# Start-up transposes interleaved with the first projection; weight splits for the last output chunk and the second up-projection step moved earlier

A Trainium2 kernel in raw Bass, reviewed for correctness before it was run.

## The reference

~~~python
import math
import jax, jax.numpy as jnp
from jax import lax
import numpy as np
D_MODEL = 1024
BATCH = 1
SEQ = 512
DEPTH = 1
N_MIXERS = 2
N_ATTN_LAYERS = (DEPTH + N_MIXERS - 1) // N_MIXERS
N_SSM_LAYERS = DEPTH // N_MIXERS
DILATION_PAIRS = ((128, 1), (512, 4), (2048, 16))
N_GROUPS = len(DILATION_PAIRS)
HEADS_PER_GROUP = 8
HEAD_DIM = 128
ROPE_THETA = 10000.0
ATTN_IN_WIDTH = N_GROUPS * 3 * HEADS_PER_GROUP * HEAD_DIM
ATTN_OUT_WIDTH = HEADS_PER_GROUP * HEAD_DIM
D_SSM = D_MODEL
SSM_GROUP_CH = 16
SSM_GROUPS = D_SSM // SSM_GROUP_CH
SSM_STATE = 64
D_FF = 2816
CONV_WIDTH = 3
DEEPNORM_ALPHA = (2.0 * DEPTH) ** 0.25
DEEPNORM_BETA = (8.0 * DEPTH) ** -0.25
LN_EPS = 1e-5
NEG_INF = -1e30
kernel_name = "hybrid_dilated_attn_s5_convffn_deepnorm"
def layer_norm(x, g, b):
    xf = x.astype(jnp.float32)
    mu = jnp.mean(xf, axis=-1, keepdims=True)
    var = jnp.mean(jnp.square(xf - mu), axis=-1, keepdims=True)
    y = (xf - mu) * lax.rsqrt(var + LN_EPS) * g.astype(jnp.float32) + b.astype(jnp.float32)
    return y.astype(x.dtype)
def rotary(t, cos, sin):
    t1, t2 = jnp.split(t, 2, axis=-1)
    return jnp.concatenate([t1 * cos - t2 * sin, t2 * cos + t1 * sin], axis=-1)
def dilated_window_group(q, k, v, window, dilation):
    B_, S_, H, E = q.shape
    steps = window // dilation
    blk = steps
    chunk = dilation * blk
    s_pad = -(-S_ // chunk) * chunk
    nb = s_pad // chunk
    L = s_pad // dilation
    def to_blocks(t):
        t = jnp.pad(t, ((0, 0), (0, s_pad - S_), (0, 0), (0, 0)))
        t = t.reshape(B_, L, dilation, H, E).transpose(0, 2, 1, 3, 4)
        return t.reshape(B_, dilation, nb, blk, H, E)
    def with_prev(t):
        prev = jnp.pad(t[:, :, :-1], ((0, 0), (0, 0), (1, 0), (0, 0), (0, 0), (0, 0)))
        return jnp.concatenate([prev, t], axis=3)
    qb = to_blocks(q)
    kk = with_prev(to_blocks(k))
    vv = with_prev(to_blocks(v))
    scores = jnp.einsum('bdnqhe,bdnkhe->bdnhqk', qb, kk,
                        preferred_element_type=jnp.float32)
    qi = jnp.arange(blk)[:, None]
    kj = jnp.arange(2 * blk)[None, :]
    rel = qi + blk - kj
    band = (rel >= 0) & (rel <= steps)
    first = (jnp.arange(nb)[:, None, None] == 0) & (kj[None] < blk)
    valid = (band[None] & ~first)[None, None, :, None]
    scores = jnp.where(valid, scores, NEG_INF)
    m = jnp.max(scores, axis=-1, keepdims=True)
    p = jnp.exp(scores - m)
    l = jnp.sum(p, axis=-1, keepdims=True)
    o = jnp.einsum('bdnhqk,bdnkhe->bdnqhe', p, vv.astype(jnp.float32))
    o = o / l.transpose(0, 1, 2, 4, 3, 5)
    lse = (m + jnp.log(l))[..., 0].transpose(0, 1, 2, 4, 3)
    o = o.reshape(B_, dilation, L, H, E).transpose(0, 2, 1, 3, 4).reshape(B_, s_pad, H, E)[:, :S_]
    lse = lse.reshape(B_, dilation, L, H).transpose(0, 2, 1, 3).reshape(B_, s_pad, H)[:, :S_]
    return o, lse
def dilated_attention(h, w_in, w_out):
    B_, S_, _ = h.shape
    qkv = (h @ w_in).reshape(B_, S_, N_GROUPS, 3, HEADS_PER_GROUP, HEAD_DIM)
    pos = jnp.arange(S_, dtype=jnp.float32)
    inv_freq = ROPE_THETA ** (-jnp.arange(0, HEAD_DIM, 2, dtype=jnp.float32) / HEAD_DIM)
    ang = pos[:, None] * inv_freq[None, :]
    cos = jnp.cos(ang)[None, :, None, None, :].astype(h.dtype)
    sin = jnp.sin(ang)[None, :, None, None, :].astype(h.dtype)
    q = rotary(qkv[:, :, :, 0], cos, sin) * (HEAD_DIM ** -0.5)
    k = rotary(qkv[:, :, :, 1], cos, sin)
    v = qkv[:, :, :, 2]
    outs, lses = [], []
    for g, (window, dilation) in enumerate(DILATION_PAIRS):
        o, lse = dilated_window_group(q[:, :, g], k[:, :, g], v[:, :, g], window, dilation)
        outs.append(o)
        lses.append(lse)
    w = jax.nn.softmax(jnp.stack(lses, axis=0), axis=0)
    o = jnp.sum(w[..., None] * jnp.stack(outs, axis=0), axis=0)
    return o.reshape(B_, S_, ATTN_OUT_WIDTH).astype(h.dtype) @ w_out
def _ssm_combine(e1, e2):
    a1r, a1i, b1r, b1i = e1
    a2r, a2i, b2r, b2i = e2
    return (a2r * a1r - a2i * a1i,
            a2r * a1i + a2i * a1r,
            a2r * b1r - a2i * b1i + b2r,
            a2r * b1i + a2i * b1r + b2i)
def s5_mixer(h, w_in, a_re, a_im, log_dt, b_re, b_im, c_re, c_im, d_skip, w_glu, b_glu, w_out):
    f32 = jnp.float32
    B_, S_, _ = h.shape
    u = (h @ w_in).astype(f32)
    ug = u.reshape(B_, S_, SSM_GROUPS, SSM_GROUP_CH)
    a_re = a_re.astype(f32)
    a_im = a_im.astype(f32)
    dt = jnp.exp(log_dt.astype(f32))[:, None]
    mag = jnp.exp(a_re * dt)
    lam_re = mag * jnp.cos(a_im * dt)
    lam_im = mag * jnp.sin(a_im * dt)
    nr, ni = lam_re - 1.0, lam_im
    den = a_re * a_re + a_im * a_im
    coef_re = ((nr * a_re + ni * a_im) / den)[..., None]
    coef_im = ((ni * a_re - nr * a_im) / den)[..., None]
    b_re = b_re.astype(f32)
    b_im = b_im.astype(f32)
    bb_re = coef_re * b_re - coef_im * b_im
    bb_im = coef_re * b_im + coef_im * b_re
    bu_re = jnp.einsum('bsgc,gnc->bsgn', ug, bb_re)
    bu_im = jnp.einsum('bsgc,gnc->bsgn', ug, bb_im)
    lr = jnp.broadcast_to(lam_re, (1, S_, SSM_GROUPS, SSM_STATE))
    li = jnp.broadcast_to(lam_im, (1, S_, SSM_GROUPS, SSM_STATE))
    _, _, xr, xi = lax.associative_scan(_ssm_combine, (lr, li, bu_re, bu_im), axis=1)
    y = (jnp.einsum('bsgn,gcn->bsgc', xr, c_re.astype(f32))
         - jnp.einsum('bsgn,gcn->bsgc', xi, c_im.astype(f32)))
    y = y.reshape(B_, S_, D_SSM) + d_skip.astype(f32) * u
    z = jax.nn.gelu(y)
    z = z * jax.nn.sigmoid(z @ w_glu.astype(f32) + b_glu.astype(f32))
    return z.astype(h.dtype) @ w_out
def conv_ffn(h, w_up, conv_w, conv_b, w_down):
    S_ = h.shape[1]
    gate, val = jnp.split(h @ w_up, 2, axis=-1)
    gp = jnp.pad(gate, ((0, 0), (CONV_WIDTH - 1, 0), (0, 0)))
    conv = conv_b
    for t in range(CONV_WIDTH):
        conv = conv + conv_w[t] * gp[:, t:t + S_]
    return (jax.nn.silu(conv) * val) @ w_down
def setup_inputs(seed: int = 0) -> dict:
    key = jax.random.key(seed)
    ks = jax.random.split(key, 20)
    f32 = jnp.float32
    def nrm(k, shape, scale):
        return jax.random.normal(k, shape, f32) * scale
    nA, nB = N_ATTN_LAYERS, N_SSM_LAYERS
    G, N, C = SSM_GROUPS, SSM_STATE, SSM_GROUP_CH
    n_idx = jnp.arange(N, dtype=f32)
    return {
        "x": nrm(ks[0], (BATCH, SEQ, D_MODEL), 1.0),
        "attn_w_in": nrm(ks[1], (nA, D_MODEL, ATTN_IN_WIDTH), D_MODEL ** -0.5),
        "attn_w_out": nrm(ks[2], (nA, ATTN_OUT_WIDTH, D_MODEL), ATTN_OUT_WIDTH ** -0.5 * DEEPNORM_BETA),
        "ssm_w_in": nrm(ks[3], (nB, D_MODEL, D_SSM), D_MODEL ** -0.5),
        "ssm_a_re": -0.5 + nrm(ks[4], (nB, G, N), 0.01),
        "ssm_a_im": jnp.tile((math.pi * n_idx)[None, None, :], (nB, G, 1)),
        "ssm_log_dt": jax.random.uniform(ks[5], (nB, G), f32, math.log(1e-3), math.log(1e-1)),
        "ssm_b_re": nrm(ks[6], (nB, G, N, C), (2.0 * C) ** -0.5),
        "ssm_b_im": nrm(ks[7], (nB, G, N, C), (2.0 * C) ** -0.5),
        "ssm_c_re": nrm(ks[8], (nB, G, C, N), N ** -0.5),
        "ssm_c_im": nrm(ks[9], (nB, G, C, N), N ** -0.5),
        "ssm_d": nrm(ks[10], (nB, D_SSM), 1.0),
        "ssm_w_glu": nrm(ks[11], (nB, D_SSM, D_SSM), D_SSM ** -0.5),
        "ssm_b_glu": nrm(ks[12], (nB, D_SSM), 0.02),
        "ssm_w_out": nrm(ks[13], (nB, D_SSM, D_MODEL), D_SSM ** -0.5 * DEEPNORM_BETA),
        "ffn_w_up": nrm(ks[14], (DEPTH, D_MODEL, 2 * D_FF), D_MODEL ** -0.5),
        "ffn_conv_w": nrm(ks[15], (DEPTH, CONV_WIDTH, D_FF), CONV_WIDTH ** -0.5),
        "ffn_conv_b": nrm(ks[16], (DEPTH, D_FF), 0.02),
        "ffn_w_down": nrm(ks[17], (DEPTH, D_FF, D_MODEL), D_FF ** -0.5 * DEEPNORM_BETA),
        "ln_g": 1.0 + nrm(ks[18], (DEPTH, 2, D_MODEL), 0.02),
        "ln_b": nrm(ks[19], (DEPTH, 2, D_MODEL), 0.02),
    }
def reference(x, attn_w_in, attn_w_out, ssm_w_in, ssm_a_re, ssm_a_im, ssm_log_dt,
              ssm_b_re, ssm_b_im, ssm_c_re, ssm_c_im, ssm_d, ssm_w_glu, ssm_b_glu,
              ssm_w_out, ffn_w_up, ffn_conv_w, ffn_conv_b, ffn_w_down, ln_g, ln_b):
    for i in range(DEPTH):
        j = i // N_MIXERS
        if i % N_MIXERS == 0:
            y = dilated_attention(x, attn_w_in[j], attn_w_out[j])
        else:
            y = s5_mixer(x, ssm_w_in[j], ssm_a_re[j], ssm_a_im[j], ssm_log_dt[j],
                         ssm_b_re[j], ssm_b_im[j], ssm_c_re[j], ssm_c_im[j], ssm_d[j],
                         ssm_w_glu[j], ssm_b_glu[j], ssm_w_out[j])
        x = layer_norm(DEEPNORM_ALPHA * x + y, ln_g[i, 0], ln_b[i, 0])
        f = conv_ffn(x, ffn_w_up[i], ffn_conv_w[i], ffn_conv_b[i], ffn_w_down[i])
        x = layer_norm(DEEPNORM_ALPHA * x + f, ln_g[i, 1], ln_b[i, 1])
    return x
_drawn_inputs = setup_inputs
def setup_inputs(seed=0):
    import zlib
    import numpy as np
    out = dict(_drawn_inputs(seed))
    spreads = {}
    factors = {'ffn_conv_b': 8.0}
    for name, (base, spread) in spreads.items():
        noise = np.random.default_rng([zlib.crc32(name.encode()), seed]).standard_normal(out[name].shape)
        drawn = base * np.exp(spread * noise) if base else spread * noise
        out[name] = __import__('jax').numpy.asarray(drawn.astype(out[name].dtype))
    for name, factor in factors.items():
        out[name] = (out[name] * factor).astype(out[name].dtype)
    return out
~~~

## The kernel before

This version passed the check below.

Parts that the change does not touch are left out, as marked.

~~~python
import math
from contextlib import ExitStack
import numpy as np
import concourse.bass as bass
from concourse import mybir
F32 = mybir.dt.float32
F32R = mybir.dt.float32r
ALU = mybir.AluOpType
ACT = mybir.ActivationFunctionType
X = mybir.AxisListType.X
P = 128
S = 512
D = 1024
KT = D // P
NR = 4
G = 3
H = 8
E = 128
PAIRS = H // 2
FF = 2816
FT = FF // P
CONV = 3
CW = 256
ALPHA = 2.0 ** 0.25
EPS = 1e-5
WARM = 12
Y_BANK = (0, 4, 6, 4)
T_BANK = (2, 0, 2, 0)
GATE_BANK, VAL_BANK = 6, 4
EARLY = 3 * P
SCALE = E ** -0.5
NEG = -1e30
CHUNKS = [(g, j) for g in range(G) for j in (0, 1)] + [(g, 2) for g in range(G)]
NC = len(CHUNKS)
QT = 12
VT = 12
OUT_CHUNKS = 4
QKV_CHUNKS = PAIRS * NC
UP0 = QKV_CHUNKS + OUT_CHUNKS
UP_STEPS = FT // 2
DOWN0 = UP0 + 2 * UP_STEPS
DOWN = FT // 2
DOWN_LOOP = 6
DOWN_TAIL = 7
C_COS, C_SIN, C_MASK, C_REP, C_SEL = 0, S, 2 * S, 2 * S + 512, 2 * S + 1536
C_ALL = C_SEL + 2 * NR
def constants():
# ... lines 48 to 71 left out
def layer(nc, x, w_in, w_out, w_up, conv_w, conv_b, w_down, ln_g, ln_b, ident_in, const_in, out):
    es = ExitStack()
    with es:
        def sb(name, shape, dt=F32, scope=es):
            return scope.enter_context(nc.sbuf_tensor(name, shape, dt))
        def sem(name):
            return es.enter_context(nc.semaphore(name))
        raw = sb("raw", [P, 3, KT * CW])
        wh = [sb(f"wh{s}", [P, KT * CW], F32R) for s in range(3)]
        wl = [sb(f"wl{s}", [P, KT * CW], F32R) for s in range(3)]
        xTh = sb("xTh", [P, KT, S], F32R)
        xTl = sb("xTl", [P, KT, S], F32R)
        ident = sb("ident", [P, P])
        convp = sb("convp", [P, 4 * FT])
        small = sb("small", [P, 64])
        with ExitStack() as s0:
            x_rows = sb("x_rows", [P, NR, D], scope=s0)
            conv_rows = sb("conv_rows", [4 * FT, P], scope=s0)
            zeros = sb("zeros", [P, CW], scope=s0)
        with ExitStack() as s1:
            qk = sb("qk", [P, 2, 2, 2, S], scope=s1)
            v = sb("v", [P, G, NR, CW], scope=s1)
# ... lines 94 to 103 left out
            mweight = sb("mweight", [P, 2, 2, 8], scope=s1)
        with ExitStack() as s2:
            res = sb("res", [P, NR, D], scope=s2)
            lnp = sb("lnp", [P, 2, D], scope=s2)
# ... lines 108 to 113 left out
        bank = es.enter_context(nc.psum_tensor("bank", [P, 8, S], F32))
        OB, SB = 3, 4
# ... lines 116 to 168 left out
        def _(sp):
            def load_qkv(c, col, n):
                sp.dma_start(cols(raw[:, n % 3, :]), w_in_v[:, :, bass.ds(col, CW)]).then_inc(raw_in[n % 3], 16)
            def column(c, pair):
                g, j = CHUNKS[c]
                return (g * 3 + j) * H * E + pair * CW
            sp.dma_start(ident[:, :], ident_in).then_inc(ident_in_s, 16)
            half, c0 = KT // 2, column(0, 0)
            sp.dma_start(cols(raw[:, 0, :])[:, :half, :], w_in_v[:, :half, c0:c0 + CW]).then_inc(first_in, 16)
            sp.dma_start(x_rows[:, :, 0:CW], x_blocks[:, :, 0:CW]).then_inc(x_in_s[0], 16)
            sp.dma_start(cols(raw[:, 0, :])[:, half:, :], w_in_v[:, half:, c0:c0 + CW]).then_inc(raw_in[0], 16)
            for q in range(1, 4):
                sp.dma_start(x_rows[:, :, q * CW:(q + 1) * CW], x_blocks[:, :, q * CW:(q + 1) * CW]).then_inc(x_in_s[q], 16)
# ... lines 182 to 188 left out
            def loads(pair, last):
                for c in range(1, NC + 1):
                    sp.wait_ge(low_ready, pair * NC + c + 1)
                    n = c + 3
                    if n < NC:
                        load_qkv(n, column(n, pair), n)
                    elif not last:
                        load_qkv(n - NC, column(n - NC, pair + 1), n)
                    else:
                        k = n - NC
                        sp.dma_start(rows(raw[:, n % 3, :]), w_out_v[:, 2 * k:2 * k + 2, :]).then_inc(raw_in[n % 3], 16)
            with sp.Fori(0, PAIRS - 1) as pair:
                loads(pair, False)
            loads(PAIRS - 1, True)
            sp.wait_ge(scores_ready, 4 * PAIRS)
            sp.dma_start(res[:, :, :], x_blocks).then_inc(res_in, 16)
# ... lines 205 to 209 left out
            def load_up(i, t):
                slot = 2 - t
                sp.dma_start(cols(raw[:, slot, :]), w_up_v[:, :, bass.ds(i * CW + t * FF, CW)]).then_inc(ff_in[t], 16)
            def load_down(m):
                t = m % 2
                sp.dma_start(rows(raw[:, 2 - t, :]), w_down_v[:, 2 * m:2 * m + 2, :]).then_inc(ff_in[t], 16)
            sp.wait_ge(low_ready, UP0 - 1)
            load_up(0, 0)
            load_up(0, 1)
            with sp.Fori(1, UP_STEPS) as i:
                sp.wait_ge(low_ready, UP0 - 1 + 2 * i)
                load_up(i, 0)
                sp.wait_ge(low_ready, UP0 + 2 * i)
                load_up(i, 1)
            for m in range(DOWN):
# ... lines 225 to 230 left out
                sp.wait_ge(ln_done, 2 * (NR + r + 1))
                sp.dma_start(out_blocks[:, r, :], res[:, r, :]).then_inc(stored, 16)
            for half in range(2):
                sp.wait_ge(ln_done, 4 * NR - 1 + half)
                hs = slice(half * S, (half + 1) * S)
                sp.dma_start(out_blocks[:, NR - 1, hs], res[:, NR - 1, hs]).then_inc(stored, 16)
            sp.wait_ge(stored, 16 * (NR + 1))
        @block.tensor
        def _(pe):
            mm = nc.tensor.matmul
            def three(o, pairs):
                n = len(pairs)
                for i, ((sh, sl), (mh, ml)) in enumerate(pairs):
                    mm(o, sh, mh, start=i == 0, stop=False)
                    mm(o, sh, ml, start=False, stop=False)
                    last = mm(o, sl, mh, start=False, stop=i == n - 1)
                return last
            pe.wait_ge(zeros_ready, 1)
            for _ in range(WARM):
                mm(bank[:, KT - 1, 0:CW], zeros[:, 0:P], zeros[:, 0:CW], start=True, stop=True)
            pe.wait_ge(ident_in_s, 16)
            for k in range(KT):
                if k % 2 == 0:
                    pe.wait_ge(x_in_s[k // 2], 16)
                for r in range(NR):
                    t = nc.tensor.transpose(bank[:, k, r * P:(r + 1) * P], x_rows[:, r, k * P:(k + 1) * P], ident[:, :])
                t.then_inc(x_turned, 1)
            def project(c, pair, free, between=None):
                g, j = CHUNKS[c]
                h3, l3 = cols(wh[c % 3][:, :]), cols(wl[c % 3][:, :])
                pe.wait_ge(low_ready, pair * NC + c + 1)
                if j < 2:
                    for hh in range(2):
                        t = 2 * c + hh
                        free(t)
                        cs = slice(hh * E, (hh + 1) * E)
                        last = three(bank[:, t % 3, :], [((h3[:, k, cs], l3[:, k, cs]), (xTh[:, k, :], xTl[:, k, :])) for k in range(KT)])
                        if hh == 0:
                            last.then_inc(qk_tile, 1)
                            if between:
                                between()
                    last.then_inc(qk_tile, 1)
                else:
                    for i in range(NR):
                        t = QT + 4 * g + i
                        free(t)
                        def tok(a, k):
                            return a[:, k, i * P:(i + 1) * P] if g == 0 else a[:, k, i:S:NR]
                        last = three(bank[:, t % 3, 0:CW], [((tok(xTh, k), tok(xTl, k)), (h3[:, k, :], l3[:, k, :])) for k in range(KT)])
                        if i < NR - 1:
                            last.then_inc(v_tile, 1)
# ... lines 282 to 291 left out
            def scores(source, hh):
                u = 2 * source + hh
                o = bank[:, SB + 2 * (u % 2):SB + 2 * (u % 2) + 2, :].rearrange("p a (c k) -> p (a c) k", k=CW)
                for t in range(4):
                    if source == 0:
                        lo = max(t - 1, 0) * P
                        last = mm(o[:, t, (P if t == 0 else 0):], qk[:, 0, 0, hh, t * P:(t + 1) * P],
                                  qk[:, 0, 1, hh, lo:(t + 1) * P], start=True, stop=True)
                    else:
                        for g in (1, 2):
                            ts = slice(t * P, (t + 1) * P)
                            last = mm(o[:, t, (g - 1) * P:g * P], qk[:, g % 2, 0, hh, ts], qk[:, g % 2, 1, hh, ts],
                                      start=True, stop=True)
                last.then_inc(scores_ready, 1)
            def turn(source, hh):
                u = 2 * source + hh
                o = bank[:, SB + 2 * source:SB + 2 * source + 2, :].rearrange("p a (c k) -> p (a c) k", k=P)
                for t in range(4):
                    own, other = prob[:, u, t, P:], prob[:, u, t, :P]
                    if source == 0:
                        last = nc.tensor.transpose(o[:, 2 * t, :], own, ident[:, :])
                        if t < 3:
                            last = nc.tensor.transpose(o[:, 2 * t + 1, :], prob[:, u, t + 1, :P], ident[:, :])
                    else:
                        nc.tensor.transpose(o[:, 2 * t, :], other, ident[:, :])
                        last = nc.tensor.transpose(o[:, 2 * t + 1, :], own, ident[:, :])
                last.then_inc(turned, 1)
            def weigh(source, hh):
# ... lines 320 to 322 left out
                for t in range(4):
                    if source == 0:
                        n = min(2, 4 - t)
                        last = mm(o[:, t * P:(t + n) * P], v[:, 0, t, hs], probT[:, source, 2 * t * P:(2 * t + n) * P],
                                  start=t == 0, stop=False, skip_group_check=True)
                    else:
                        for g in (1, 2):
                            last = mm(o[:, t:S:NR], v[:, g, t, hs], pt[:, 2 * t + g - 1, :],
                                      start=False, stop=t == 3 and g == 2, skip_group_check=True)
                last.then_inc(summed, 1)
            def trade():
                o = bank[:, OB, 0:P].rearrange("p (s a h r t) -> p s a h r t", s=2, a=2, h=2, r=NR)
                for s in range(2):
                    for r in range(NR):
                        last = mm(o[:, s, :, :, r, :], repT[:, s, r, :], stats[:, 0, 1 - s, :, :], start=True, stop=True)
                last.then_inc(stats_sent, 1)
            def attend(pair, last_pair):
                free = bank_free(pair)
                project(1, pair, free)
# ... lines 342 to 364 left out
                    weigh(source, hh)
                turn_next(0, 0)
                turn_next(1, 0)
                def rest():
                    weigh_next(0, 0)
                    turn_next(0, 1)
                    weigh_next(1, 0)
                    turn_next(1, 1)
                if last_pair:
                    pe.wait_ge(v_stored, pair * VT + VT)
                    project_out(0, range(0, 3))
                    rest()
                    project_out(0, range(3, 6))
                else:
                    def between():
                        pe.wait_ge(v_stored, pair * VT + VT)
                        rest()
                    project(0, pair + 1, bank_free_next(pair), between=between)
                weigh_next(0, 1)
                weigh_next(1, 1)
            h3, l3 = cols(wh[0][:, :]), cols(wl[0][:, :])
            for k in range(KT):
                if k in (0, KT // 2):
                    pe.wait_ge(first_low if k == 0 else low_ready, 1)
                pe.wait_ge(xl_ready, max(k + 1, 2))
                for w, a in ((h3, xTh), (h3, xTl), (l3, xTh)):
                    for hh in range(2):
                        last = mm(bank[:, hh, :], w[:, k, hh * E:(hh + 1) * E], a[:, k, :], start=k == 0 and a is xTh and w is h3,
                                  stop=k == KT - 1 and w is l3)
                        if k == KT - 1 and w is l3:
                            last.then_inc(qk_tile, 1)
            pe.wait_ge(conv_in_s, 32)
            nc.tensor.transpose(bank[:, SB, 0:4 * FT], conv_rows[:, :], ident[0:4 * FT, 0:4 * FT]).then_inc(conv_turned, 1)
            def project_out(r, heads):
                b = Y_BANK[r]
                ts = slice(r * P, (r + 1) * P)
                first, final = (4, 3) if r == NR - 1 else (0, H - 1)
                if r == 3:
                    pe.wait_ge(z_ready, 2 * 2)
                for n, h in enumerate(heads):
                    if r == 0:
                        pe.wait_ge(low_ready, QKV_CHUNKS + h // 2 + 1)
                        if h >= H - 2:
                            pe.wait_ge(head_low, h + 1)
                    if r >= 1 and n == H - 2:
                        turn_x1(r - 1)
                    w_h, w_l = rows(wh[h // 2][:, :])[:, h % 2, :], rows(wl[h // 2][:, :])[:, h % 2, :]
                    for st, w in ((oTh, w_h), (oTh, w_l), (oTl, w_h)):
                        for half in range(2):
# ... lines 414 to 417 left out
                if h == final:
                    last.then_inc(y_ready, 1)
            def turn_x1(r):
                o = bank[:, T_BANK[r]:T_BANK[r] + 2, :].rearrange("p a (k l) -> p (a k) l", l=P)
                pe.wait_ge(ln_done, 2 * (r + 1))
                if r >= 2:
                    pe.wait_ge(x1l_ready, r - 1)
                for k in range(KT):
                    last = nc.tensor.transpose(o[:, k, :], res[:, r, k * P:(k + 1) * P], ident[:, :])
                last.then_inc(x1_turned, 1)
            with pe.Fori(0, PAIRS - 1) as pair:
                attend(pair, False)
            attend(PAIRS - 1, True)
            project_out(0, range(6, H))
            for r in range(1, NR - 1):
                project_out(r, range(H))
            project_out(NR - 1, [4, 5, 6, 7, 0, 1, 2, 3])
            def up(t, f, lo, hi, slot):
                h3, l3, cs = cols(wh[slot + t][:, :]), cols(wl[slot + t][:, :]), slice(f * P, (f + 1) * P)
                return three(bank[:, (GATE_BANK, VAL_BANK)[t] + f, lo:hi],
                             [((h3[:, k, cs], l3[:, k, cs]), (xTh[:, k, lo:hi], xTl[:, k, lo:hi])) for k in range(KT)])
            pe.wait_ge(x1l_ready, NR - 1)
            for t in range(2):
                pe.wait_ge(low_ready, UP0 + t + 1)
                if t == 1:
                    turn_x1(NR - 1)
# ... lines 444 to 447 left out
            for t in range(2):
                for f in range(2):
                    up(t, f, EARLY, S, 2).then_inc(val_ready if t else gate_ready, 1)
            with pe.Fori(1, UP_STEPS) as i:
                for t in range(2):
                    pe.wait_ge(low_ready, 2 * i + UP0 + t + 1)
                    for f in range(2):
                        up(t, f, 0, S, 0).then_inc(val_ready if t else gate_ready, 1)
            def down(m, tiles, finish, halves=(0, 1)):
                s = down_slot(m)
                h_h, h_l = half_slot(xTh, m), half_slot(xTl, m)
                for r in tiles:
                    ts = slice(r * P, (r + 1) * P)
                    for k in range(2):
                        for hid, w in ((h_h, wh[s]), (h_h, wl[s]), (h_l, wh[s])):
                            for half in halves:
                                first = m == 0 and k == 0 and hid is h_h and w is wh[s]
                                last = mm(bank[:, 2 * r + half, :], hid[:, k, ts], rows(w[:, :])[:, k, half * S:(half + 1) * S],
                                          start=first, stop=finish and k == 1 and hid is h_l)
# ... lines 467 to 470 left out
            for m in range(2):
                down_ready(m)
                down(m, range(2), False)
                if m == 0:
                    pe.wait_ge(hidden_ready, FT)
                down(m, range(2, NR), False).then_inc(down_used, 1)
            with pe.Fori(1, DOWN_LOOP // 2) as i:
                for t in range(2):
                    pe.wait_ge(low_ready, 2 * i + DOWN0 + t + 1)
                    pe.wait_ge(hl_ready, 2 * i + t + 1)
                    down(t + 2, range(NR), False).then_inc(down_used, 1)
            down_ready(DOWN_LOOP)
            down(DOWN_LOOP, range(NR), False).then_inc(down_used, 1)
            for r in range(NR - 1):
                for m in range(DOWN_TAIL, DOWN):
                    if r == 0:
                        down_ready(m)
                    last = down(m, [r], m == DOWN - 1)
                last.then_inc(y_ready, 1)
            for half in range(2):
                for m in range(DOWN_TAIL, DOWN):
                    last = down(m, [NR - 1], m == DOWN - 1, [half])
                last.then_inc(y_ready if half else y_half, 1)
        @block.scalar
        def _(sc):
            act_ = nc.scalar.activation
            def high(n_sem, count, src, dst):
                sc.wait_ge(n_sem, count)
                act_(dst[:, :], src, ACT.Copy).then_inc(high_ready, 1)
            def high_qkv(c, pair):
                high(raw_in[c % 3], pair * 48 + 16 * (c // 3 + 1), raw[:, c % 3, :], wh[c % 3])
            first = KT // 2 * CW
            sc.wait_ge(first_in, 16)
            act_(wh[0][:, 0:first], raw[:, 0, 0:first], ACT.Copy).then_inc(first_high, 1)
            for k in range(KT):
                sc.wait_ge(x_turned, k + 1)
                act_(xTh[:, k, :], bank[:, k, :], ACT.Copy).then_inc(xh_ready, 1)
                if k == 1:
                    sc.wait_ge(raw_in[0], 16)
                    act_(wh[0][:, first:], raw[:, 0, first:], ACT.Copy).then_inc(high_ready, 1)
            high_qkv(1, 0)
            high_qkv(2, 0)
            sc.wait_ge(conv_turned, 1)
            act_(convp[:, :], bank[:, SB, 0:4 * FT], ACT.Copy).then_inc(conv_ready, 1)
            def next_high(c, pair):
                g, j = CHUNKS[c % NC]
                if j < 2:
                    sc.wait_ge(qk_tile, (pair + c // NC) * QT + 2 * (c % NC) + 2)
                else:
                    sc.wait_ge(v_tile, pair * VT + 4 * (g + 1))
                high_qkv(c + 3, pair)
            def exps(u, pair):
                sc.wait_ge(shift_ready, pair * 4 + u + 1)
                for t in range(4):
                    lo = P if u < 2 and t == 0 else 0
                    c = 4 * (u % 2) + t
                    last = act_(prob[:, u, t, lo:], prob[:, u, t, lo:], ACT.Exp, bias=stats[:, 0, u // 2, 0, c:c + 1],
                                accum_out=stats[:, 0, u // 2, 1, c:c + 1])
                last.then_inc(probs_ready, 1)
            def store_v(g, tiles, pair):
                for i in tiles:
                    t = 4 * g + i
                    sc.wait_ge(v_tile, pair * VT + t + 1)
                    act_(v[:, g, i, :], bank[:, (QT + t) % 3, 0:CW], ACT.Copy).then_inc(v_stored, 1)
            next_high(0, 0)
            def attend(pair, last_pair):
# ... lines 537 to 541 left out
                    next_high(c, pair)
                store_v(0, range(4), pair)
                next_high(6, pair)
                store_v(1, (0,), pair)
                exps(2, pair)
                store_v(1, (1, 2), pair)
                exps(3, pair)
                store_v(1, (3,), pair)
                next_high(7, pair)
                store_v(2, (0,), pair)
                sc.wait_ge(merge_step, pair * 7 + 4)
                act_(mweight[:, :, :, :], merge[:, 1:3, :, :], ACT.Exp).then_inc(mweight_ready, 1)
                store_v(2, (1, 2, 3), pair)
                for n, (source, hh) in enumerate([(0, 0), (1, 0), (0, 1), (1, 1)]):
                    if n == 2:
                        next_high(8, pair)
                    sc.wait_ge(turned, pair * 4 + n + 1)
                    if n >= 2:
                        sc.wait_ge(summed, pair * 4 + n - 1)
                    act_(probT[:, source, 0:S], bank[:, SB + 2 * source, :], ACT.Copy).then_inc(turned_act, 1)
                head(0, pair)
                if not last_pair:
                    next_high(9, pair)
                head(1, pair)
            def head(hh, pair):
                sc.wait_ge(summed, pair * 4 + 2 * hh + 2)
                act_(oTh[:, bass.ds(2 * pair + hh, 1), :], bank[:, OB:OB + 1, :], ACT.Copy).then_inc(head_high, 1)
            with sc.Fori(0, PAIRS - 1) as pair:
                attend(pair, False)
            attend(PAIRS - 1, True)
            high(raw_in[0], 16 * (QKV_CHUNKS // 3 + 1 + 0) + 16, raw[:, 0, :], wh[3])
            for r in range(NR):
                if r == NR - 2:
                    for t in range(2):
                        sc.wait_ge(out_used, t + 1)
                        high(ff_in[t], 16, raw[:, 2 - t, :], wh[2 + t])
                sc.wait_ge(x1_turned, r + 1)
                act_(xTh[:, :, r * P:(r + 1) * P], bank[:, T_BANK[r]:T_BANK[r] + 2, :].rearrange("p a (k l) -> p (a k) l", l=P),
                     ACT.Copy).then_inc(x1h_ready, 1)
            def hidden_high(m):
                sc.wait_ge(hidden_ready, 2 * m + 2)
                act_(half_slot(xTh, m), hidden[:, 2 * m:2 * m + 2, :], ACT.Copy).then_inc(hh_ready, 1)
            def tap_two(i):
                for f in range(2):
                    sc.wait_ge(gate_ready, 2 * i + f + 1)
                    act_(cv[:, f, :], bank[:, GATE_BANK + f, :], ACT.Identity, scale=convp[:, bass.ds(2 * i + (2 * FT + f), 1)],
                         bias=convp[:, bass.ds(2 * i + (3 * FT + f), 1)]).then_inc(tap2, 1)
            def up_step(i):
                for f in range(2):
                    sc.wait_ge(tap0, 2 * i + f + 1)
                    act_(act[:, f, :], cv[:, f, :], ACT.Silu).then_inc(gated, 1)
                sc.wait_ge(gate_ready, 2 * i + 2)
                high(ff_in[0], 16 * i + 32, raw[:, 2, :], wh[0])
                sc.wait_ge(gated, 2 * i + 2)
                sc.wait_ge(val_ready, 2 * i + 2)
                high(ff_in[1], 16 * i + 32, raw[:, 1, :], wh[1])
            tap_two(0)
            with sc.Fori(0, UP_STEPS - 1) as i:
                up_step(i)
                tap_two(i + 1)
            hidden_high(0)
            hidden_high(1)
            up_step(UP_STEPS - 1)
            for m in range(2, DOWN):
                used = {DOWN_LOOP: None, 7: 5, 8: 4, 9: 5, 10: 6}.get(m, m - 2)
                if used is not None:
                    sc.wait_ge(down_used, used + 1)
                high(ff_in[m % 2], 16 * (UP_STEPS + m // 2 + 1), raw[:, 2 - m % 2, :], wh[down_slot(m)])
                hidden_high(m)
        @block.vector
        def _(dv):
            tt, ts_, stt = nc.vector.tensor_tensor, nc.vector.tensor_scalar, nc.vector.scalar_tensor_tensor
            def low(count, src, hi, dst):
                dv.wait_ge(high_ready, count)
                tt(dst[:, :], src, hi[:, :].bitcast(F32), ALU.subtract).then_inc(low_ready, 1)
            def low_qkv(c, pair):
                low(pair * NC + c + 1, raw[:, c % 3, :], wh[c % 3], wl[c % 3])
            nc.vector.memset(zeros[:, :], 0.0).then_inc(zeros_ready, 1)
            first = KT // 2 * CW
            dv.wait_ge(first_high, 1)
            tt(wl[0][:, 0:first], raw[:, 0, 0:first], wh[0][:, 0:first].bitcast(F32), ALU.subtract).then_inc(first_low, 1)
            for k in range(KT):
                dv.wait_ge(xh_ready, k + 1)
                tt(xTl[:, k, :], bank[:, k, :], xTh[:, k, :].bitcast(F32), ALU.subtract).then_inc(xl_ready, 1)
                if k == 2:
                    dv.wait_ge(high_ready, 1)
                    tt(wl[0][:, first:], raw[:, 0, first:], wh[0][:, first:].bitcast(F32), ALU.subtract).then_inc(low_ready, 1)
            low_qkv(1, 0)
            low_qkv(2, 0)
# ... lines 631 to 646 left out
            def mask(source, pair):
# ... lines 648 to 656 left out
                for hh in range(2):
# ... lines 658 to 661 left out
                    if source == 0:
                        nc.vector.tensor_reduce(stats[:, 0, source, 0, c:c + 1], prob[:, u, 0, P:], X, ALU.max, negate=True)
                    nc.vector.tensor_reduce(stats[:, 0, source, 0, c + t0:c + 4], prob[:, u, t0:, :], X, ALU.max, negate=True).then_inc(shift_ready, 1)
            def merge_sources(pair):
                step = [0]
# ... lines 667 to 681 left out
            def scale(pair):
                dv.wait_ge(coef_ready, pair + 1)
                for source, hh in ((0, 0), (1, 0), (0, 1), (1, 1)):
                    u = 2 * source + hh
                    for t in range(4):
                        lo = P if source == 0 and t == 0 else 0
                        c = 4 * hh + t
                        last = ts_(prob[:, u, t, lo:], prob[:, u, t, lo:], coef[:, source, c:c + 1], None, ALU.mult)
# ... lines 690 to 692 left out
            def attend(pair, last_pair):
# ... lines 694 to 699 left out
                    rope(c, pair)
                    low_qkv(c + 3, pair)
                low_qkv(9, pair)
                mask(1, pair)
                low_qkv(10, pair)
                merge_sources(pair)
                scale(pair)
                def store_turned(n, source):
                    dv.wait_ge(turned, pair * 4 + n + 1)
                    if n >= 2:
                        dv.wait_ge(summed, pair * 4 + n - 1)
                    w = S if source else 3 * P
                    nc.vector.tensor_copy(probT[:, source, S:S + w], bank[:, SB + 2 * source + 1, 0:w]).then_inc(turned_dve, 1)
                store_turned(0, 0)
                store_turned(1, 1)
                low_qkv(11, pair)
                if not last_pair:
                    rope(0, pair + 1, (0,))
                store_turned(2, 0)
                store_turned(3, 1)
                head(0, pair)
                if not last_pair:
                    rope(0, pair + 1, (1,))
                    low_qkv(12, pair)
                head(1, pair)
            def head(hh, pair):
                dv.wait_ge(head_high, pair * 2 + hh + 1)
                h = bass.ds(2 * pair + hh, 1)
                tt(oTl[:, h, :], bank[:, OB:OB + 1, :], oTh[:, h, :].bitcast(F32), ALU.subtract).then_inc(head_low, 1)
            with dv.Fori(0, PAIRS - 1) as pair:
                attend(pair, False)
            attend(PAIRS - 1, True)
            low(UP0, raw[:, 0, :], wh[3], wl[3])
            def layer_norm(i, r):
                n = NR * i + r
                b = (Y_BANK[r], 2 * r)[i]
                halves = [slice(0, S), slice(S, D)]
                if n >= 1:
                    dv.wait_ge(ln_done, 2 * n)
                for half, hs in enumerate(halves):
                    if n == 2 * NR - 1 and half == 0:
                        dv.wait_ge(y_half, 1)
                    else:
                        dv.wait_ge(y_ready, n + 1)
                    stt(zrow[:, hs], res[:, r, hs], ALPHA, bank[:, b + half, :], ALU.mult, ALU.add).then_inc(z_ready, 1)
                    if n == 2 * NR - 1 and half == 0:
                        dv.wait_ge(z_ready, 2 * n + 1)
                        nc.vector.bn_stats(small[:, 0:6], zrow[:, hs])
                for half, hs in enumerate(halves):
                    if n == 2 * NR - 1 and half == 0:
                        continue
                    dv.wait_ge(z_ready, 2 * n + 1 + half)
                    last = nc.vector.bn_stats(small[:, 6 * half:6 * half + 6], zrow[:, hs])
                last.then_inc(ln_stats, 1)
# ... lines 754 to 758 left out
                    dv.wait_ge(ln_in, 32 * i + 32)
                for hs in halves:
                    stt(zrow[:, hs], zrow[:, hs], small[:, 12:13], lnp[:, 0, hs], ALU.subtract, ALU.mult).then_inc(centred, 1)
                dv.wait_ge(rstd_ready, n + 1)
                for half, hs in enumerate(halves):
                    dv.wait_ge(centred, 2 * n + half + 1)
                    stt(res[:, r, hs], zrow[:, hs], small[:, 14:15], lnp[:, 1, hs], ALU.mult, ALU.add).then_inc(ln_done, 1)
            def x1_low(r):
                ts = slice(r * P, (r + 1) * P)
                dv.wait_ge(x1h_ready, r + 1)
                tt(xTl[:, :, ts], bank[:, T_BANK[r]:T_BANK[r] + 2, :].rearrange("p a (k l) -> p (a k) l", l=P), xTh[:, :, ts].bitcast(F32),
                   ALU.subtract).then_inc(x1l_ready, 1)
            dv.wait_ge(res_in, 16)
            for r in range(NR):
                layer_norm(0, r)
                if 1 <= r < NR - 1:
                    x1_low(r - 1)
                if r == NR - 2:
                    low(UP0 + 1, raw[:, 2, :], wh[2], wl[2])
                    x1_low(r)
                    low(UP0 + 2, raw[:, 1, :], wh[3], wl[3])
            x1_low(NR - 1)
            def up_step(i):
                for f in range(2):
                    dv.wait_ge(tap2, 2 * i + f + 1)
                    stt(cv[:, f, 1:], bank[:, GATE_BANK + f, 0:S - 1], convp[:, bass.ds(2 * i + (FT + f), 1)], cv[:, f, 1:],
                        ALU.mult, ALU.add).then_inc(tap1, 1)
                for f in range(2):
                    dv.wait_ge(tap1, 2 * i + f + 1)
                    stt(cv[:, f, 2:], bank[:, GATE_BANK + f, 0:S - 2], convp[:, bass.ds(2 * i + f, 1)], cv[:, f, 2:],
                        ALU.mult, ALU.add).then_inc(tap0, 1)
                low(2 * i + UP0 + 3, raw[:, 2, :], wh[0], wl[0])
                for f in range(2):
                    dv.wait_ge(gated, 2 * i + f + 1)
                    dv.wait_ge(val_ready, 2 * i + f + 1)
                    tt(hidden[:, bass.ds(2 * i + f, 1), :], act[:, f:f + 1, :], bank[:, VAL_BANK + f:VAL_BANK + f + 1, :],
                       ALU.mult).then_inc(hidden_ready, 1)
                low(2 * i + UP0 + 4, raw[:, 1, :], wh[1], wl[1])
            def hidden_low(m):
                dv.wait_ge(hh_ready, m + 1)
                tt(half_slot(xTl, m), hidden[:, 2 * m:2 * m + 2, :], half_slot(xTh, m).bitcast(F32), ALU.subtract).then_inc(hl_ready, 1)
            with dv.Fori(0, UP_STEPS - 1) as i:
                up_step(i)
            hidden_low(0)
            hidden_low(1)
            up_step(UP_STEPS - 1)
            for m in range(2, DOWN):
                s = down_slot(m)
                low(DOWN0 + m + 1, raw[:, 2 - m % 2, :], wh[s], wl[s])
                hidden_low(m)
            for r in range(NR):
                layer_norm(1, r)
        @block.gpsimd
        def _(pool):
            def add_terms(c, pair):
                g, j = CHUNKS[c]
                for hh in range(2):
                    pool.wait_ge(rope_terms, pair * QT + 2 * c + hh + 1)
                    a, b = qk[:, g % 2, j, hh:hh + 1, :], swapped[:, hh:hh + 1, :]
                    if g > 0:
                        a, b = tiles(a), natural(b)
                    nc.gpsimd.tensor_tensor(a, a, b, ALU.add).then_inc(rotated, 1)
            nc.gpsimd.memset(small[:, 16:17], -0.5).then_inc(exponent, 1)
            add_terms(0, 0)
            def attend(pair, last_pair):
                for c in range(1, 6):
                    add_terms(c, pair)
                if not last_pair:
                    add_terms(0, pair + 1)
            with pool.Fori(0, PAIRS - 1) as pair:
                attend(pair, False)
            attend(PAIRS - 1, True)
            pool.wait_ge(exponent, 1)
            for n in range(2 * NR):
                pool.wait_ge(ln_stats, 3 * n + 3)
                nc.gpsimd.tensor_tensor(small[:, 14:15], small[:, 13:14], small[:, 16:17], ALU.pow).then_inc(rstd_ready, 1)
def kernel(x, attn_w_in, attn_w_out, ffn_w_up, ffn_conv_w, ffn_conv_b, ffn_w_down, ln_g, ln_b, **unused):
    import concourse.bacc as bacc
    from concourse.bass_utils import run_bass_kernel_spmd
    nc = bacc.Bacc("TRN2", target_bir_lowering=False, num_devices=1)
    arrays = {
        "x": x, "w_in": attn_w_in, "w_out": attn_w_out, "w_up": ffn_w_up, "conv_w": ffn_conv_w,
# ... lines 841 to 844 left out
    args = [nc.dram_tensor(f"in_{n}", a.shape, F32, kind="ExternalInput").ap() for n, a in arrays.items()]
    out = nc.dram_tensor("out", (1, S, D), F32, kind="ExternalOutput").ap()
# ... lines 847 to 850 left out
~~~

## The change

The change shortens the idle stretches of the tensor engine at the phase boundaries. The x transposes are spread through the first projection, so matmuls start after four blocks, with fewer warm-up matmuls. The high/low split of the last output-weight chunk moves between the two heads of the last pair. The split of the up-projection weights for step 1 is done while the last layer-norm rows finish, so that step 1 can follow step 0 without waiting for its weights.

~~~diff
--- before.py
+++ after.py
@@ -22,9 +22,9 @@
 CONV = 3
 CW = 256
 ALPHA = 2.0 ** 0.25
 EPS = 1e-5
-WARM = 12
+WARM = 9
 Y_BANK = (0, 4, 6, 4)
 T_BANK = (2, 0, 2, 0)
 GATE_BANK, VAL_BANK = 6, 4
 EARLY = 3 * P
@@ -248,9 +248,9 @@
             pe.wait_ge(zeros_ready, 1)
             for _ in range(WARM):
                 mm(bank[:, KT - 1, 0:CW], zeros[:, 0:P], zeros[:, 0:CW], start=True, stop=True)
             pe.wait_ge(ident_in_s, 16)
-            for k in range(KT):
+            def turn_x(k):
                 if k % 2 == 0:
                     pe.wait_ge(x_in_s[k // 2], 16)
                 for r in range(NR):
                     t = nc.tensor.transpose(bank[:, k, r * P:(r + 1) * P], x_rows[:, r, k * P:(k + 1) * P], ident[:, :])
@@ -382,9 +382,14 @@
                     project(0, pair + 1, bank_free_next(pair), between=between)
                 weigh_next(0, 1)
                 weigh_next(1, 1)
             h3, l3 = cols(wh[0][:, :]), cols(wl[0][:, :])
+            for k in range(4):
+                turn_x(k)
             for k in range(KT):
+                if k in (2, 4):
+                    turn_x(k + 2)
+                    turn_x(k + 3)
                 if k in (0, KT // 2):
                     pe.wait_ge(first_low if k == 0 else low_ready, 1)
                 pe.wait_ge(xl_ready, max(k + 1, 2))
                 for w, a in ((h3, xTh), (h3, xTl), (l3, xTh)):
@@ -559,23 +564,27 @@
                     if n >= 2:
                         sc.wait_ge(summed, pair * 4 + n - 1)
                     act_(probT[:, source, 0:S], bank[:, SB + 2 * source, :], ACT.Copy).then_inc(turned_act, 1)
                 head(0, pair)
-                if not last_pair:
+                if last_pair:
+                    high(raw_in[0], pair * 48 + 80, raw[:, 0, :], wh[3])
+                else:
                     next_high(9, pair)
                 head(1, pair)
             def head(hh, pair):
                 sc.wait_ge(summed, pair * 4 + 2 * hh + 2)
                 act_(oTh[:, bass.ds(2 * pair + hh, 1), :], bank[:, OB:OB + 1, :], ACT.Copy).then_inc(head_high, 1)
             with sc.Fori(0, PAIRS - 1) as pair:
                 attend(pair, False)
             attend(PAIRS - 1, True)
-            high(raw_in[0], 16 * (QKV_CHUNKS // 3 + 1 + 0) + 16, raw[:, 0, :], wh[3])
             for r in range(NR):
                 if r == NR - 2:
                     for t in range(2):
                         sc.wait_ge(out_used, t + 1)
                         high(ff_in[t], 16, raw[:, 2 - t, :], wh[2 + t])
+                if r == NR - 1:
+                    sc.wait_ge(y_ready, NR)
+                    high(ff_in[0], 32, raw[:, 2, :], wh[0])
                 sc.wait_ge(x1_turned, r + 1)
                 act_(xTh[:, :, r * P:(r + 1) * P], bank[:, T_BANK[r]:T_BANK[r] + 2, :].rearrange("p a (k l) -> p (a k) l", l=P),
                      ACT.Copy).then_inc(x1h_ready, 1)
             def hidden_high(m):
@@ -585,19 +594,25 @@
                 for f in range(2):
                     sc.wait_ge(gate_ready, 2 * i + f + 1)
                     act_(cv[:, f, :], bank[:, GATE_BANK + f, :], ACT.Identity, scale=convp[:, bass.ds(2 * i + (2 * FT + f), 1)],
                          bias=convp[:, bass.ds(2 * i + (3 * FT + f), 1)]).then_inc(tap2, 1)
-            def up_step(i):
+            def gate(i):
                 for f in range(2):
                     sc.wait_ge(tap0, 2 * i + f + 1)
                     act_(act[:, f, :], cv[:, f, :], ACT.Silu).then_inc(gated, 1)
+            def up_step(i):
+                gate(i)
                 sc.wait_ge(gate_ready, 2 * i + 2)
                 high(ff_in[0], 16 * i + 32, raw[:, 2, :], wh[0])
                 sc.wait_ge(gated, 2 * i + 2)
                 sc.wait_ge(val_ready, 2 * i + 2)
                 high(ff_in[1], 16 * i + 32, raw[:, 1, :], wh[1])
+            high(ff_in[1], 32, raw[:, 1, :], wh[1])
             tap_two(0)
-            with sc.Fori(0, UP_STEPS - 1) as i:
+            gate(0)
+            sc.wait_ge(gated, 2)
+            tap_two(1)
+            with sc.Fori(1, UP_STEPS - 1) as i:
                 up_step(i)
                 tap_two(i + 1)
             hidden_high(0)
             hidden_high(1)
@@ -717,9 +732,11 @@
                     rope(0, pair + 1, (0,))
                 store_turned(2, 0)
                 store_turned(3, 1)
                 head(0, pair)
-                if not last_pair:
+                if last_pair:
+                    low(UP0, raw[:, 0, :], wh[3], wl[3])
+                else:
                     rope(0, pair + 1, (1,))
                     low_qkv(12, pair)
                 head(1, pair)
             def head(hh, pair):
@@ -728,9 +745,8 @@
                 tt(oTl[:, h, :], bank[:, OB:OB + 1, :], oTh[:, h, :].bitcast(F32), ALU.subtract).then_inc(head_low, 1)
             with dv.Fori(0, PAIRS - 1) as pair:
                 attend(pair, False)
             attend(PAIRS - 1, True)
-            low(UP0, raw[:, 0, :], wh[3], wl[3])
             def layer_norm(i, r):
                 n = NR * i + r
                 b = (Y_BANK[r], 2 * r)[i]
                 halves = [slice(0, S), slice(S, D)]
@@ -776,29 +792,34 @@
                 if r == NR - 2:
                     low(UP0 + 1, raw[:, 2, :], wh[2], wl[2])
                     x1_low(r)
                     low(UP0 + 2, raw[:, 1, :], wh[3], wl[3])
+            low(UP0 + 3, raw[:, 2, :], wh[0], wl[0])
             x1_low(NR - 1)
-            def up_step(i):
+            low(UP0 + 4, raw[:, 1, :], wh[1], wl[1])
+            def up_step(i, split=True):
                 for f in range(2):
                     dv.wait_ge(tap2, 2 * i + f + 1)
                     stt(cv[:, f, 1:], bank[:, GATE_BANK + f, 0:S - 1], convp[:, bass.ds(2 * i + (FT + f), 1)], cv[:, f, 1:],
                         ALU.mult, ALU.add).then_inc(tap1, 1)
                 for f in range(2):
                     dv.wait_ge(tap1, 2 * i + f + 1)
                     stt(cv[:, f, 2:], bank[:, GATE_BANK + f, 0:S - 2], convp[:, bass.ds(2 * i + f, 1)], cv[:, f, 2:],
                         ALU.mult, ALU.add).then_inc(tap0, 1)
-                low(2 * i + UP0 + 3, raw[:, 2, :], wh[0], wl[0])
+                if split:
+                    low(2 * i + UP0 + 3, raw[:, 2, :], wh[0], wl[0])
                 for f in range(2):
                     dv.wait_ge(gated, 2 * i + f + 1)
                     dv.wait_ge(val_ready, 2 * i + f + 1)
                     tt(hidden[:, bass.ds(2 * i + f, 1), :], act[:, f:f + 1, :], bank[:, VAL_BANK + f:VAL_BANK + f + 1, :],
                        ALU.mult).then_inc(hidden_ready, 1)
-                low(2 * i + UP0 + 4, raw[:, 1, :], wh[1], wl[1])
+                if split:
+                    low(2 * i + UP0 + 4, raw[:, 1, :], wh[1], wl[1])
             def hidden_low(m):
                 dv.wait_ge(hh_ready, m + 1)
                 tt(half_slot(xTl, m), hidden[:, 2 * m:2 * m + 2, :], half_slot(xTh, m).bitcast(F32), ALU.subtract).then_inc(hl_ready, 1)
-            with dv.Fori(0, UP_STEPS - 1) as i:
+            up_step(0, False)
+            with dv.Fori(1, UP_STEPS - 1) as i:
                 up_step(i)
             hidden_low(0)
             hidden_low(1)
             up_step(UP_STEPS - 1)
~~~

## The check

The check is the build for the chip, then a run in the instruction-level simulator with its race detector on. The run must end, and the outputs must be finite and agree with the reference within bounds. The ways it can end:

A. it passes
B. a data race: two accesses to the same memory (SBUF, PSUM or DRAM) that nothing orders, a PSUM bank conflict among them
C. a semaphore race: a wait that different increments can meet, or an increment or clear that is not ordered with a wait and can change what the wait sees
D. deadlock or hang: instructions wait on each other for ever, whether the build finds the cycle, the simulator stops, or the run times out
E. NaN or inf turns up in an output or on the way
F. wrong values: finite, but they differ from the reference by more than the check allows
G. a read of memory that was never written or still holds another tile's data, or an access out of bounds
H. the build refuses the kernel: no space, an operand or instruction that the hardware rules do not allow, or a check of the builder such as low-precision accumulation
I. the chip stops the program with an error

## The review, before the run

**Up-projection step 1, PSUM banks 6/7 and 4/5 (least trust).** PE's loop is unchanged: `with pe.Fori(1, UP_STEPS) as i`, whose only wait is `pe.wait_ge(low_ready, 2 * i + UP0 + t + 1)`. For i=1 that means `low_ready` 43 before the gate banks and 44 before the value banks.

In the old kernel those two increments came from DVE's `up_step(0)`. `low(2 * i + UP0 + 3, ...)` stood after the four `stt` taps that read `bank[:, GATE_BANK + f, ...]`. `low(2 * i + UP0 + 4, ...)` stood after the `hidden` multiply that reads `VAL_BANK + f`. One semaphore therefore said two things: the weights are split, and the banks of the previous step are drained. ACT's `tap_two(0)` read was covered too, because the taps wait on `tap2`.

The new DVE order is `low(UP0 + 3, ...)`, `x1_low(NR - 1)`, `low(UP0 + 4, ...)`, and only then `up_step(0, False)`. Counts 43 and 44 can now be reached before any reader of step 0's banks has run. 43 even precedes `x1_low(3)`, whose result PE needs for the columns `EARLY:S`.

After `up(1, 1, EARLY, S, 2)` PE can go straight to `up(0, 0, 0, S, 0)` and restart bank 6. Meanwhile ACT's `tap_two(0)` and DVE's taps may still read banks 6 and 7. For t=1, 44 does not depend on DVE's step-0 read of banks 4 and 5. `up` and `three` contain no waits, and PE waits on none of `tap0`, `tap2`, `gated` or `hidden_ready` here. Nothing orders these pairs. The Trainium skill's PSUM page says that such overlap in one bank and quadrant raises a collision and returns wrong data.

From i=2 on, 45 and 46 again come from `up_step(1)` after its reads, so only i=1 is unguarded.

**wh[3]/wl[3] during the last pair.** They are s2 buffers, apparently laid over s1. `high(raw_in[0], pair * 48 + 80, ...)` now runs after `summed` 14 instead of 16. ACT has already waited `turned` 16, so PE's reads of `prob` are over, but `weigh(0, 1)` and `weigh(1, 1)` may still read `v` and `probT`. Safety depends on offsets in the omitted allocations. `res` is 16 KB like `qk`, and `lnp` covers the first 8 of `v`'s 12 KB. This is a second possible race, not settled by the shown lines.

**Counts.** 3*48+80 = 224 equals the old `16*13+16`. `high_ready` runs 40 (`wh[3]`), 41, 42, 43 (`wh[0]`), 44 (`wh[1]`), then 45 from `up_step(1)`, which matches DVE's `low` order. `ff_in` 32 is the step-1 load, and `up_step(1)` waits for 48.

**wh[0]/wh[1] reuse.** `sc.wait_ge(y_ready, NR)` covers the last `project_out` reads. Safe.

**raw slots.** SP reloads raw[2] for step 2 after `low_ready` 43 and raw[1] after 44, when both splits have read them. Safe.

**cv and act on ACT.** `sc.wait_ge(gated, 2)` stands before `tap_two(1)` overwrites `cv`. `gate(1)` waits on `tap0`, which follows DVE's read of `act` for step 0. Safe.

**Start-up.** Banks 0 and 1 are reused only after `xl_ready` 2. `turn_x(4)` and `turn_x(5)` run at k=2, and `turn_x(6)` and `turn_x(7)` at k=4, before k=4..7 need `xl_ready` 5..8. The interleaved transposes use banks 4 to 7, outside the open groups in banks 0 and 1. `qk` may overwrite `x_rows` only after `qk_tile`, which follows every transpose. Safe.

**Deadlock.** `y_ready` 4 needs `turn_x1(2)`, whose inputs do not depend on ACT's new wait. The step-1 loads need only `low_ready` 41 and 42. In the last pair PE's heads 3 to 5 need `low_ready` 39, produced before DVE's new `low(UP0, ...)`. No cycle found.

**Numerics.** The arithmetic is unchanged. Wrong values would follow only from the race.

A 5%, B 87%, C 1%, D 2%, E 1%, F 2%, G 1%, H 1%, I 0%
Forecast: B

## The result

The version failed with a data race.

~~~text
PsumBankConflict: PSUM bank conflict (core 0): PE WRITE(bank) and the earlier Activation READ(bank) both use PSUM bank 6, partitions 0-31, and nothing orders them: the earlier instruction is Activation instruction #199 and engine PE is only synchronized with Activation instructions through #197. Two engines may not access one 2048-byte PSUM bank within the same 32-partition quadrant at the same time, reads included and whether or not their bytes overlap (here partitions 0-127 on Activation and 0-127 on PE): the bank is one single-ported RAM per partition and the hardware does not arbitrate. On trn2 the NEFF runs to completion and NRT reports TRAINIUM_NC_ERROR_TYPE_PSUM_COLLISION (NRT_EXEC_COMPLETED_WITH_ERR, code 1004), a colliding read can return corrupted data and a colliding Activation or DVE write is mostly dropped; measured for every pairing of a PE write, an Activation read or write and a DVE read or write in one block, clean across quadrants and across banks. Order the two with a semaphore wait, or put them on different banks. (neuron-cc's scheduler fences such pairs, in a pass concourse does not run; Tile serializes the accesses to each PSUM bank.)
Prior Instruction I-3117 : ACT Activation wait:S[gate_ready]>=1 out=[dt.float32@cv_set:[[1024, 128], [1, 512]]] in=[dt.float32@bank_set+3072:[[4096, 128], [1, 512]], dt.float32@convp_set+66:[[88, 128], [1, 1]], dt.float32@convp_set+44:[[88, 128], [1, 1]], 0] func=ActivationFunctionType.Identity  update:S[tap2]++1
Current Instruction I-2245 :  PE Matmult wait:S[low_ready]>=R[PE_tmp_2242] out=[dt.float32@bank_set+3072:[[4096, 128], [1, 512]]] in=[dt.float32r@xTh_set:[[4096, 128], [1, 512]], dt.float32r@wh0_set:[[2048, 128], [1, 128]]] start_tensor_calc=True stop_tensor_calc=False tile_size=(128, 128) tile_position=(0, 0) 
~~~

## The repair

A later version passed the same check. Against the failing version:

~~~diff
--- before.py
+++ after.py
@@ -451,18 +451,19 @@
                     up(t, f, 0, EARLY, 2)
             pe.wait_ge(x1l_ready, NR)
             for t in range(2):
                 for f in range(2):
                     up(t, f, EARLY, S, 2).then_inc(val_ready if t else gate_ready, 1)
             with pe.Fori(1, UP_STEPS) as i:
                 for t in range(2):
                     pe.wait_ge(low_ready, 2 * i + UP0 + t + 1)
                     for f in range(2):
+                        pe.wait_ge(hidden_ready if t else tap0, 2 * i + (f - 1))
                         up(t, f, 0, S, 0).then_inc(val_ready if t else gate_ready, 1)
             def down(m, tiles, finish, halves=(0, 1)):
                 s = down_slot(m)
                 h_h, h_l = half_slot(xTh, m), half_slot(xTl, m)
                 for r in tiles:
                     ts = slice(r * P, (r + 1) * P)
                     for k in range(2):
                         for hid, w in ((h_h, wh[s]), (h_h, wl[s]), (h_l, wh[s])):
                             for half in halves:
~~~

## Why

**The fault.** The change takes the split of step 1's weights away from the drain of step 0's PSUM banks, but PE keeps only the one wait that used to cover both. In PE's loop, shared by both versions, the sole wait before the banks are restarted is `pe.wait_ge(low_ready, 2 * i + UP0 + t + 1)`. `NC` is 9, so `QKV_CHUNKS` is 36 and `UP0` is 40. Trip i=1 therefore waits for `low_ready` 43 (gate) and 44 (value).

Before the change, DVE's `up_step(0)` produced 43 after the four `stt` taps that read `GATE_BANK + f`. It produced 44 after the multiply that reads `VAL_BANK + f`. The taps wait on `tap2`, so ACT's read in `tap_two(0)` was covered as well.

After the change, `low(UP0 + 3, raw[:, 2, :], wh[0], wl[0])` and `low(UP0 + 4, raw[:, 1, :], wh[1], wl[1])` stand ahead of `up_step(0, False)`. Counts 43 and 44 still say that the weights are split. They no longer say that anyone has read step 0's banks.

**The message.** The earlier instruction reads `bank_set+3072`. That is 6 × 512, so bank 6. Its wait `gate_ready>=1` and its `convp` offsets 44 (2·22) and 66 (3·22) make it `tap_two(0)` with f=0. The PE instruction writes the same bank, takes its weights from `wh0`, has `start_tensor_calc=True` and waits on `low_ready` against a register. It is the first matmul of `up(0, 0, 0, S, 0)` in the loop.

The trip can be counted. Trip i=2 waits for 45, which DVE's `up_step(1)` produces after `up_step(0)`, and that already implies step 0's taps. Only i=1 is open.

The tool has PE synchronized with ACT through #197 and the read at #199. This fits #197 being the last copy into `xTh`, which PE knows through `x1l_ready`, and #198 being the split of `wh[1]`. That numbering is an inference.

**The repair.** It is one line: `pe.wait_ge(hidden_ready if t else tap0, 2 * i + (f - 1))`. Tile f of step i-1 raises `tap0` to 2(i-1)+f+1, which equals 2i+f-1, the value waited for.

That increment is on the last of the three readers of gate bank f: ACT's tap, then the `tap1` op, then the `tap0` op, chained by `tap2` and `tap1`. `hidden_ready` reaches the same number after the multiply that reads value bank f. So every reader of each of the four banks is ordered before PE's next write. This cures the fault rather than silencing the check.

The wait closes no cycle, since step 0's taps and multiply need nothing from PE's step 1. From i=2 on, `low_ready` already gave the order, so the line matters only for i=1.

The repair contains nothing else. The start-up transposes, `WARM = 9` and the earlier split of `wh[3]` stay unchanged in the later version, which passed, so that check objects to none of them.

**Not settled.** The tool stopped at the first pair. DVE's reads of banks 6 and 7, ACT's read of bank 7 and DVE's reads of banks 4 and 5 are unordered by the same reasoning, but no message shows them. The message proves missing order, not that the two accesses overlapped in time.

## On a chip

Yes, whenever the timing lets PE arrive early. By the Trainium skill's page "PSUM — Partial Sum Buffer", a matmul write that meets a ScalarE or VectorE read in one bank and quadrant is not arbitrated: the run ends with status 1004 and the read can return wrong data. By the code, PE could also overwrite step 0's gate before the taps have read it; how often either would happen is not shown.

## The review in hindsight

The review forecast B and named the pair that the tool reported. The deciding step was to ask what `low_ready` 43 and 44 had meant in the old kernel, namely "the weights are split, and the banks of the previous step are drained". It then placed the moved `low` calls ahead of `up_step(0, False)` in DVE's order. Noticing that PE's `up` and `three` contain no waits closed the other way in which the pair could have been ordered.

It also limited the fault correctly to trip i=1, by observing that 45 and 46 come from `up_step(1)`.

Its second suspicion, `wh[3]`/`wl[3]` written while `weigh` may still read `v` and `probT`, depended on allocations left out of the text. It was marked as not settled. The repaired version keeps that early split and passes, so the check finds no race there. No real flaw.

## What to carry to other kernels

When work is moved earlier, list everything that its semaphore increment had implied through its old place in program order, and not only the data it names. Here one count meant both "operand ready" and "PSUM bank drained", and the hoist kept only the first meaning. After such a move, find for each restarted bank the last access, read or write, on every other engine and the wait that covers it. Check the peeled or first trip separately, because later trips may still be ordered by the old chain.
